# A change to a kernel

A Trainium2 kernel in Tile. Each change is traced through the code before it is run; then its result is given, and at the end why.

## The inputs

From the reference program:

~~~python
D_MODEL = 1024
BATCH = 1
SEQ = 1024
DEPTH = 1
HEAD_DIM = 64
RET_HEADS = 8
ATTN_HEADS = 8
ATTN_KV_HEADS = 2
ATTN_GROUP = ATTN_HEADS // ATTN_KV_HEADS
RET_WIDTH = RET_HEADS * HEAD_DIM
ATTN_WIDTH = ATTN_HEADS * HEAD_DIM
KV_WIDTH = ATTN_KV_HEADS * HEAD_DIM
MIX_WIDTH = RET_WIDTH + ATTN_WIDTH
IN_PROJ_WIDTH = 4 * RET_WIDTH + ATTN_WIDTH + 2 * KV_WIDTH
CHUNK = 128
WINDOW = 128
BLOCK = 128
PLE_DIM = 256
FFN_HIDDEN = ((8 * D_MODEL + 767) // 768) * 256
ALPHA = (2.0 * DEPTH) ** 0.25
BETA = (8.0 * DEPTH) ** -0.25
LN_EPS = 1e-5
GN_EPS = 1e-5
NEG_INF = -1e30
kernel_name = "hybrid_retention_swa_deepnorm_encoder"
_drawn_inputs = setup_inputs
def setup_inputs(seed: int = 0) -> dict:
    key = jax.random.key(seed)
    ks = jax.random.split(key, 18)
    nrm = lambda k, shape, scale: jax.random.normal(k, shape, jnp.float32) * scale
    base_log2 = -5.0 - jnp.arange(RET_HEADS, dtype=jnp.float32)
    return {
        "x": nrm(ks[0], (BATCH, SEQ, D_MODEL), 1.0),
        "p": nrm(ks[1], (DEPTH, BATCH, SEQ, PLE_DIM), 1.0),
        "w_in": nrm(ks[2], (DEPTH, D_MODEL, IN_PROJ_WIDTH), D_MODEL ** -0.5),
        "ret_decay_fwd": base_log2[None] + nrm(ks[3], (DEPTH, RET_HEADS), 0.1),
        "ret_decay_bwd": base_log2[None] + nrm(ks[4], (DEPTH, RET_HEADS), 0.1),
        "ret_gn_gain": 1.0 + nrm(ks[5], (DEPTH, RET_WIDTH), 0.02),
        "attn_sink": nrm(ks[6], (DEPTH, ATTN_HEADS), 0.5),
        "w_out": nrm(ks[7], (DEPTH, MIX_WIDTH, D_MODEL), BETA * MIX_WIDTH ** -0.5),
        "ln1_gain": 1.0 + nrm(ks[8], (DEPTH, D_MODEL), 0.02),
        "ln1_bias": nrm(ks[9], (DEPTH, D_MODEL), 0.02),
        "w_ffn_gate": nrm(ks[10], (DEPTH, D_MODEL, FFN_HIDDEN), D_MODEL ** -0.5),
        "w_ffn_up": nrm(ks[11], (DEPTH, D_MODEL, FFN_HIDDEN), D_MODEL ** -0.5),
        "w_ffn_down": nrm(ks[12], (DEPTH, FFN_HIDDEN, D_MODEL), BETA * FFN_HIDDEN ** -0.5),
        "w_ple_proj": nrm(ks[13], (DEPTH, PLE_DIM, D_MODEL), BETA * PLE_DIM ** -0.5),
        "w_ple_gate": nrm(ks[14], (DEPTH, D_MODEL, D_MODEL), D_MODEL ** -0.5),
        "ln2_gain": 1.0 + nrm(ks[15], (DEPTH, D_MODEL), 0.02),
        "ln2_bias": nrm(ks[16], (DEPTH, D_MODEL), 0.02),
    }
def setup_inputs(seed=0):
    import zlib
    import numpy as np
    out = dict(_drawn_inputs(seed))
    spreads = {}
    factors = {'ret_gn_gain': 8.0,
     'attn_sink': 8.0,
     'ln1_gain': 2.96,
     'ln1_bias': 2.809,
     'ln2_gain': 2.864,
     'ln2_bias': 2.858}
    for name, (base, spread) in spreads.items():
        noise = np.random.default_rng([zlib.crc32(name.encode()), seed]).standard_normal(out[name].shape)
        drawn = base * np.exp(spread * noise) if base else spread * noise
        out[name] = __import__('jax').numpy.asarray(drawn.astype(out[name].dtype))
    for name, factor in factors.items():
        out[name] = (out[name] * factor).astype(out[name].dtype)
    return out
~~~

## The kernel

This version passes the check below.

~~~python
import concourse.bass as bass
import concourse.tile as tile
from concourse import mybir
F32 = mybir.dt.float32
F32R = mybir.dt.float32r
AF = mybir.ActivationFunctionType
ALU = mybir.AluOpType
AX = mybir.AxisListType
PSUM = bass.MemoryType.PSUM
P = 128
S = 1024
D = 1024
KT = D // P
NT = S // P
HF = 512
NPAIR = 4
HID = 2816
NHID = HID // P
ALPHA = 2.0 ** 0.25
EPS = 1e-5
NKT = 3 * P
WARM = 7
NSC = 4
C_ID, C_DP, C_DN, C_MF, C_MB, C_BD = 0, 128, 256, 384, 512, 640
C_QF, C_QB, C_BASE = 768, 896, 1024
C_KF, C_KB, C_MH, C_TWO = 1408, 1409, 1410, 1411
C_W = 1412
def layer(tc, xT, xn, w_first, w_mt, w_rv, w_out, w_pg, w_pe, pT, w_gu, w_dn,
          consts, dec_b, dec_c, sink, gng, lnp, out):
    nc = tc.nc
    act, dve, pool, pe, sp = nc.scalar, nc.vector, nc.gpsimd, nc.tensor, nc.sync
    import contextlib
    es = contextlib.ExitStack()
    ent = es.enter_context
    cp = ent(tc.tile_pool(name="cp", bufs=1))
    big = ent(tc.tile_pool(name="big", bufs=1))
    wp = ent(tc.tile_pool(name="wp", bufs=4))
    ps = ent(tc.tile_pool(name="ps", bufs=2, space=PSUM))
    uid = [0]
    def nm(s):
        uid[0] += 1
        return f"{s}{uid[0]}"
    def bank(tag, shape=(P, HF)):
        return ps.tile(list(shape), F32, tag=tag, bufs=NB[tag], name=nm("b" + tag))
    NB = {"mm": 2, "s": 2, "t": 2, "o": 2}
    ring = [t for k in range(4) for t in NB if k < NB[t]]
    rot = [0]
    def anybank(shape=(P, HF)):
        rot[0] += 1
        return bank(ring[rot[0] % 8], shape)
    def split(raw, hi, lo):
        act.activation(hi, raw, AF.Copy)
        dve.tensor_tensor(lo, raw, hi.bitcast(F32), ALU.subtract)
    def mm3(o, lh, ll, rh, rl, start, stop):
        pe.matmul(o, lh, rh, start=start, stop=False)
        pe.matmul(o, lh, rl, start=False, stop=False)
        pe.matmul(o, ll, rh, start=False, stop=stop)
    last = {}
    def cmm(key, *args, **kw):
        ins = pe.matmul(*args, **kw)
        if key in last:
            tc.add_manual_dep(ins.ins, last[key], mybir.DependencyInfo(
                mybir.DependencyClass.NoSync, mybir.DependencyReason.DATA), reason="accumulation order")
        last[key] = ins.ins.name
    def rawt(w):
        return wp.tile([P, w], F32, tag="raw", bufs=2, name=nm("raw"))
    def unit(src, pl=None, tag="w", cut=1):
        r = rawt(HF)
        sp.dma_start(r, src)
        t = (pl or wp).tile([P, 2, HF], F32R, tag=tag, bufs=4, name=nm("w"))
        split(r, t[:, 0, :], t[:, 1, :])
        return t
    def unit2(src, pl=None, tag="w"):
        r = rawt(2 * HF)
        sp.dma_start(r, src)
        ts = []
        for i in range(2):
            t = (pl or wp).tile([P, 2, HF], F32R, tag=tag, bufs=4, name=nm("w"))
            split(r[:, i * HF:(i + 1) * HF], t[:, 0, :], t[:, 1, :])
            ts.append(t)
        return ts
    def big8(tag):
        return big.tile([P, 2, S], F32R, tag=tag, bufs=4, name=nm("H"))
    bp = es.enter_context(contextlib.ExitStack())
    bpool = bp.enter_context(tc.tile_pool(name="bp", bufs=1))
    def bt(shape, tag, bufs=None, dt=F32):
        return bpool.tile(list(shape), dt, tag=tag, bufs=bufs, name=nm(tag))
    zero = bt([P, HF], "sq", 2, mybir.dt.bfloat16)
    pool.memset(zero, 0.0)
    zb = bank("o")
    for _ in range(WARM):
        pe.matmul(zb, zero[:, :P], zero, start=True, stop=True)
    xr4 = bt([P, 4, S], "rv")
    xraw = [xr4[:, k, :] for k in range(4)] + [bt([P, S], t) for t in ("pt", "qq", "av")] + [bt([P, S], "rkq", 3)]
    xs = []
    st = {}
    for (m, h), t in zip([(m, h) for m in range(4) for h in range(2)], [t for t in ("mm", "t", "s", "o") for _ in range(NB[t])]):
        st[m, h] = bank(t)
    wf = []
    for kt in range(KT):
        r = xraw[kt]
        xt = big8(f"H{kt // 4}")
        if kt == 0:
            w0 = rawt(2 * HF)
            sp.dma_start(w0[:, :HF], w_first[0][:, :HF])
            for h in range(2):
                sl = slice(h * HF, (h + 1) * HF)
                sp.dma_start(r[:, sl], xT[kt][:, sl])
            sp.dma_start(w0[:, HF:], w_first[0][:, HF:])
            def first_w(j):
                wt_ = wp.tile([P, 2, HF], F32R, tag="w", bufs=4, name=nm("w"))
                wr = w0[:, j * HF:(j + 1) * HF]
                dve.tensor_copy(wt_[:, 0, :], wr)
                dve.tensor_tensor(wt_[:, 1, :], wr, wt_[:, 0, :].bitcast(F32), ALU.subtract)
                return wt_
            wf = [first_w(0)]
        else:
            if kt % 2 == 0:
                wf = unit2(w_first[kt // 2])
            sp.dma_start(r, xT[kt])
        if kt == 1:
            wf.append(first_w(1))
        w = wf[kt % 2]
        for h in range(2):
            sl = slice(h * HF, (h + 1) * HF)
            split(r[:, sl], xt[:, 0, sl], xt[:, 1, sl])
        xs.append(xt)
        for m, h in ([(m, h) for m in range(4) for h in range(2)] if kt else [(m, h) for h in range(2) for m in range(4)]):
            sl = slice(h * HF, (h + 1) * HF)
            mm3(st[m, h], w[:, 0, m * P:(m + 1) * P], w[:, 1, m * P:(m + 1) * P],
                xt[:, 0, sl], xt[:, 1, sl], kt == 0, kt == KT - 1)
    cst = cp.tile([P, C_W], F32, name="cst")
    sp.dma_start(cst, consts)
    ident = cst[:, C_ID:C_ID + P]
    skb = cp.tile([P, 8], F32, name="skb")
    sp.dma_start(skb, sink.partition_broadcast(P))
    gn = cp.tile([P, 4], F32, name="gn")
    sp.dma_start(gn, gng)
    rr = cp.tile([P, 24], F32, name="rr")
    sp.dma_start(rr[:, 0:16], dec_b.partition_broadcast(P))
    for h in range(2):
        sp.dma_start(rr[64 * h:64 * h + 64, 16:24], dec_c[h].partition_broadcast(64))
    lt = cp.tile([P, 4, 24], F32, name="lt")
    t_, u_, d_, m_ = (lt[:, i, :] for i in range(4))
    pool.tensor_tensor(t_, cst[:, C_TWO:C_TWO + 1].to_broadcast([P, 24]), rr, ALU.pow)
    dve.tensor_scalar(u_, t_, -1.0, 1.0, ALU.mult, ALU.add)
    act.activation(rr, u_, AF.Ln)
    dve.tensor_scalar(d_, u_, 1.0, None, ALU.subtract)
    dve.tensor_scalar(m_, d_, 0.0, None, ALU.is_equal)
    dve.tensor_tensor(d_, d_, m_, ALU.subtract)
    dve.tensor_tensor(rr, rr, m_, ALU.subtract)
    dve.reciprocal(m_, d_)
    dve.tensor_tensor(rr, rr, m_, ALU.mult)
    lg = cp.tile([P, 24], F32, name="lg")
    dve.scalar_tensor_tensor(lg, rr, -1.0, t_, ALU.mult, ALU.mult)
    kd = cp.tile([P, 2, 8], F32, name="kd")
    act.activation(kd[:, 0, :], lg[:, 0:8], AF.Exp, scale=cst[:, C_KF:C_KF + 1])
    act.activation(kd[:, 1, :], lg[:, 8:16], AF.Exp, scale=cst[:, C_KB:C_KB + 1])
    cd = cp.tile([P, 8], F32, name="cd")
    act.activation(cd, lg[:, 16:24], AF.Exp, scale=float(P))
    def slope(i, g):
        return 2.0 ** -(i + 4 * g + 1)
    def ev_rk(b, rk, h):
        act.activation(rk[:, h * HF:(h + 1) * HF], b, AF.Copy, scale=0.125)
    def ev_rq(b, rq, h):
        dve.tensor_copy(rq[:, h * HF:(h + 1) * HF], b)
    def ev_aq(b, qs, h, i):
        sl = slice(h * HF, (h + 1) * HF)
        for g in range(2):
            sc_ = 0.125 / slope(i, g)
            a = slice(64 * g, 64 * g + 64)
            z = slice(64 * (1 - g), 64 * (1 - g) + 64)
            act.activation(qs[g][a, sl], b[a], AF.Copy, scale=sc_)
            dve.scalar_tensor_tensor(qs[g][z, sl], b[a], sc_, qs[g][a, sl].bitcast(F32), ALU.mult, ALU.subtract)
    def new_pair():
        return (bt([P, S], "rkq", 3), bt([P, S], "rkq", 3),
                [bt([P, S], "aq", 3, F32R) for _ in range(2)])
    pairs = [new_pair()]
    k1 = [bt([P, S], f"k1{g}", dt=F32R) for g in range(2)]
    klo = bt([P, S], "klo", dt=F32R)
    for h in range(2):
        ev_rk(st[0, h], pairs[0][0], h)
        ev_rq(st[1, h], pairs[0][1], h)
    for h in range(2):
        sl = slice(h * HF, (h + 1) * HF)
        b = st[2, h]
        for g in range(2):
            a = slice(64 * g, 64 * g + 64)
            z = slice(64 * (1 - g), 64 * (1 - g) + 64)
            act.activation(k1[g][a, sl], b[a], AF.Copy)
            dve.tensor_tensor(klo[a, sl], b[a], k1[g][a, sl].bitcast(F32), ALU.subtract)
            act.activation(k1[g][z, sl], b[a], AF.Copy)
    for h in range(2):
        ev_aq(st[3, h], pairs[0][2], h, 0)
    queue = []
    def take(k):
        for _ in range(min(k, len(queue))):
            queue.pop(0)()
    def mtile(idx, evac):
        hold = {}
        def load():
            hold["w"] = unit2(w_mt[idx])
        def step(h, kt):
            if kt == 0:
                hold["b"] = bank("mm")
            b, w = hold["b"], hold["w"][kt // 4]
            c = slice((kt % 4) * P, (kt % 4 + 1) * P)
            sl = slice(h * HF, (h + 1) * HF)
            mm3(b, w[:, 0, c], w[:, 1, c], xs[kt][:, 0, sl], xs[kt][:, 1, sl], kt == 0, kt == KT - 1)
            if kt == KT - 1:
                evac(b, h)
        return load, [lambda h=h, kt=kt: step(h, kt) for h in range(2) for kt in range(KT)]
    def enqueue(tiles):
        tiles[0][0]()
        for n, (load, steps) in enumerate(tiles):
            if n + 1 < len(tiles):
                nxt, first = tiles[n + 1][0], steps[0]
                def both(nxt=nxt, first=first):
                    nxt()
                    first()
                steps = [both] + steps[1:]
            queue.extend(steps)
    av = bt([P, NT, P], "av")
    avt = []
    def ev_av(b, h):
        tmp = bt([P, HF], "ym", 2)
        dve.tensor_copy(tmp, b)
        avt.append(tmp)
    def av_turn(h):
        tb = bank("t", (P, 4, P))
        for j in range(4):
            pe.transpose(tb[:, j, :], avt[h][:, j * P:(j + 1) * P], ident)
        act.activation(av[:, 4 * h:4 * h + 4, :], tb, AF.Copy)
    rv = bt([P, NT, HF], "rv")
    def proj_rv():
        wr = []
        def load():
            for kt in range(KT):
                r = rawt(HF)
                sp.dma_start(r, w_rv[kt])
                t = big.tile([P, 2, HF], F32R, tag="A", bufs=8, name=nm("A")) if kt < 6 else \
                    bt([P, 2, HF], ("pt", "qq")[kt - 6], dt=F32R)
                split(r, t[:, 0, :], t[:, 1, :])
                wr.append(t)
        hold = {}
        def step(t, kt):
            if kt == 0:
                hold["b"] = bank("mm")
            b = hold["b"]
            c = slice(t * P, (t + 1) * P)
            mm3(b, xs[kt][:, 0, c], xs[kt][:, 1, c], wr[kt][:, 0, :], wr[kt][:, 1, :], kt == 0, kt == KT - 1)
            if kt == KT - 1:
                if t % 2:
                    dve.tensor_copy(rv[:, t, :], b)
                else:
                    act.activation(rv[:, t, :], b, AF.Copy)
        return load, [lambda t=t, kt=kt: step(t, kt) for t in range(NT) for kt in range(KT)]
    class Retention:
        def __init__(self, i, y):
            self.i, self.y = i, y
            self.rk, self.rq, _ = pairs[i]
            self.A = [bt([P, NT - 1, P], f"kv{d}") for d in range(2)]
            self.kdec, self.pt, self.qq, self.ym = {}, {}, {}, {}
            self.qd = bt([P, 2, P], "qd")
            for d, c in ((0, C_QF), (1, C_QB)):
                act.activation(self.qd[:, d, :], cst[:, c:c + P], AF.Exp, scale=lg[:, 16 + 4 * d + i:17 + 4 * d + i])
            self.dt = bt([P, 2, P], "dt")
            for h in range(2):
                e = bt([P, 2, P], "sq", 2)
                act.activation(e[:, 0, :], cst[:, C_DP:C_DP + P], AF.Exp, scale=lg[:, 2 * i + h:2 * i + h + 1])
                act.activation(e[:, 1, :], cst[:, C_DN:C_DN + P], AF.Exp, scale=lg[:, 8 + 2 * i + h:9 + 2 * i + h])
                pool.tensor_tensor(e, e, cst[:, C_MF:C_MF + 2 * P].rearrange("p (a b) -> p a b", a=2), ALU.mult)
                pool.tensor_tensor(self.dt[:, h, :], e[:, 0, :], e[:, 1, :], ALU.add)
        def keys(self, q):
            i = self.i
            tb = bank("t", (P, 2, P))
            for j in range(2):
                n = 2 * q + j
                pe.transpose(tb[:, j, :], self.rk[:, n * P:(n + 1) * P], ident)
            kdec = self.kdec[q] = bt([P, 2, 2, P], "kdec")
            for d in range(2):
                dve.tensor_tensor(
                    kdec[:, d].rearrange("p n (h e) -> p n h e", h=2),
                    tb.rearrange("p n (h e) -> p n h e", h=2),
                    kd[:, d, 2 * i:2 * i + 2].unsqueeze(1).unsqueeze(3).to_broadcast([P, 2, 2, 64]),
                    ALU.mult)
        def kv(self, q):
            b = bank("t", (P, 2, 2, P))
            js = [[j for j in range(2) if 2 * q + j != (7, 0)[d]] for d in range(2)]
            for d in range(2):
                for j in js[d]:
                    pe.matmul(b[:, d, j, :], self.kdec[q][:, d, j, :], rv[:, 2 * q + j, self.i * P:(self.i + 1) * P],
                              start=True, stop=True)
            for d in range(2):
                j0, j1 = js[d][0], js[d][-1] + 1
                dve.tensor_tensor(self.A[d][:, 2 * q + j0 - d:2 * q + j1 - d, :], b[:, d, j0:j1, :],
                                  cst[:, C_BD:C_BD + P].unsqueeze(1).to_broadcast([P, j1 - j0, P]), ALU.mult)
        def scan(self):
            i, A = self.i, self.A
            for n in range(1, 7):
                dve.scalar_tensor_tensor(A[0][:, n, :], A[0][:, n - 1, :], cd[:, i:i + 1], A[0][:, n, :],
                                         ALU.mult, ALU.add)
                k = 6 - n
                dve.scalar_tensor_tensor(A[1][:, k, :], A[1][:, k + 1, :], cd[:, 4 + i:5 + i], A[1][:, k, :],
                                         ALU.mult, ALU.add)
        def scores(self, hh):
            pt = self.pt[hh] = bt([P, 2, 4, P], "pt")
            for h in range(2):
                b = bank("s", (P, 4, P))
                for j in range(4):
                    c = slice((4 * hh + j) * P, (4 * hh + j + 1) * P)
                    pe.matmul(b[:, j, :], self.rk[64 * h:64 * h + 64, c], self.rq[64 * h:64 * h + 64, c],
                              start=True, stop=True)
                dve.tensor_tensor(pt[:, h], b, self.dt[:, h, :].unsqueeze(1).to_broadcast([P, 4, P]), ALU.mult)
            qq = self.qq[hh] = bt([P, 2, 4, P], "qq")
            for d in range(2):
                dve.tensor_tensor(qq[:, d], self.rq[:, hh * HF:(hh + 1) * HF].rearrange("p (n c) -> p n c", n=4),
                                  self.qd[:, d, :].unsqueeze(1).to_broadcast([P, 4, P]), ALU.mult)
        def out(self, hh, js):
            i = self.i
            if js[0] == 0:
                self.o = bank("o", (P, 4, P))
            o, pt, qq = self.o, self.pt[hh], self.qq[hh]
            for j in js:
                n = 4 * hh + j
                cr = [(qq[:, d, j, :], self.A[d][:, (n - 1, n)[d], :]) for d in range(2) if n != (0, 7)[d]]
                def inner(h, start, stop):
                    e = slice(64 * h, 64 * h + 64)
                    pe.matmul(o[:, j, e], pt[:, h, j, :], rv[:, n, i * P + 64 * h:i * P + 64 * h + 64],
                              start=start, stop=stop)
                if len(cr) == 2:
                    pe.matmul(o[:, j, :], *cr[0], start=True, stop=False)
                    inner(0, False, False)
                    inner(1, False, False)
                    pe.matmul(o[:, j, :], *cr[1], start=False, stop=True)
                else:
                    for h in range(2):
                        e = slice(64 * h, 64 * h + 64)
                        pe.matmul(o[:, j, e], cr[0][0], cr[0][1][:, e], start=True, stop=False)
                        inner(h, False, True)
        def norm(self, hh):
            o = self.o
            og = o.rearrange("p n (h e) -> p (n h) e", h=2)
            sm = bt([P, 3, 8], "sm", 2)
            dve.tensor_reduce(sm[:, 0, :], og, AX.X, ALU.add, negate=True)
            ym = self.ym[hh] = bt([P, 8, 64], "ym", 2)
            dve.scalar_tensor_tensor(ym, sm[:, 0, :].unsqueeze(2).to_broadcast([P, 8, 64]), 1.0 / 64, og,
                                     ALU.mult, ALU.add)
            sq = bt([P, 8, 64], "sq", 2)
            act.activation(sq, ym, AF.Square)
            dve.tensor_reduce(sm[:, 1, :], sq, AX.X, ALU.add)
            dve.tensor_scalar(sm[:, 1, :], sm[:, 1, :], 1.0 / 64, EPS, ALU.mult, ALU.add)
            pool.tensor_tensor(sm[:, 2, :], sm[:, 1, :], cst[:, C_MH:C_MH + 1].to_broadcast([P, 8]), ALU.pow)
            dve.tensor_tensor(ym, ym, sm[:, 2, :].unsqueeze(2).to_broadcast([P, 8, 64]), ALU.mult)
        def turn(self, hh):
            ymf = self.ym[hh].rearrange("p (n h) e -> p n (h e)", h=2)
            tb = bank("t", (P, 4, P))
            for j in range(4):
                pe.transpose(tb[:, j, :], ymf[:, j, :], ident)
            act.activation(self.y[:, hh * HF:(hh + 1) * HF].rearrange("p (n c) -> p n c", n=4), tb, AF.Copy,
                           scale=gn[:, self.i:self.i + 1])
    def span(n):
        return max(n - 1, 0), min(n + 2, NT)
    class Attention:
        def __init__(self, i, y):
            self.i, self.y, self.qs = i, y, pairs[i][2]
            self.st, self.sc, self.pt, self.o, self.rb = {}, {}, {}, {}, {}
        def scores(self, n):
            i, qs = self.i, self.qs
            hh, j = divmod(n, 4)
            if j == 0:
                self.st[hh] = bt([P, 4, 4, 2], "st", 2)
            st_ = self.st[hh]
            lo, hi = span(n)
            nk = (hi - lo) * P
            tc0 = C_BASE + (lo - n + 1) * P
            qc = slice(n * P, (n + 1) * P)
            sc = self.sc[n] = [bt([P, NKT + 4], "sc", NSC) for _ in range(2)]
            for g in range(2):
                pool.tensor_copy(sc[g][:, nk:nk + 1], skb[:, 2 * i + g:2 * i + g + 1])
            for g in range(2):
                a = slice(64 * g, 64 * g + 64)
                b = bank("s")
                pe.matmul(b[:, :nk], qs[g][:, qc], k1[g][:, lo * P:hi * P], start=True, stop=False)
                pe.matmul(b[:, :nk], qs[g][a, qc], klo[a, lo * P:hi * P], start=False, stop=True)
                dve.tensor_tensor_reduce(sc[g][:, :nk], cst[:, tc0:tc0 + nk], b[:, :nk], slope(i, g),
                                         skb[:, 2 * i + g:2 * i + g + 1], ALU.add, ALU.max, st_[:, 0, j, g:g + 1])
            dve.tensor_scalar(st_[:, 1, j, :], st_[:, 0, j, :], -1.0, None, ALU.mult)
            for g in range(2):
                act.activation(sc[g][:, :nk + 1], sc[g][:, :nk + 1], AF.Exp, bias=st_[:, 1, j, g:g + 1],
                               accum_out=st_[:, 2, j, g:g + 1])
        def turn(self, n):
            lo, hi = span(n)
            self.pt[n] = []
            for g in range(2):
                tb = bank("t", (P, 4, P))
                for kb in range(hi - lo):
                    pe.transpose(tb[:, kb, :], self.sc[n][g][:, kb * P:(kb + 1) * P], ident)
                p_ = bt([P, 3, P], "ptr", 4)
                act.activation(p_[:, :hi - lo, :], tb[:, :hi - lo, :], AF.Copy)
                self.pt[n].append(p_)
        def values(self, n):
            hh, j = divmod(n, 4)
            lo, hi = span(n)
            if j == 0:
                self.o[hh] = bank("o", (P, 4, P))
            for kb in range(hi - lo):
                for g in range(2):
                    pe.matmul(self.o[hh][64 * g:64 * g + 64, j, :], av[:, lo + kb, 64 * g:64 * g + 64],
                              self.pt[n][g][:, kb, :], start=kb == 0, stop=kb == hi - lo - 1)
            if j == 3:
                act.activation(self.half(hh), self.o[hh], AF.Copy)
                st_ = self.st[hh]
                dve.reciprocal(st_[:, 3], st_[:, 2])
                rb = self.rb[hh] = bt([P, 4, 2, 64], "sq", 2)
                pool.tensor_copy(rb, st_[:, 3].unsqueeze(3).to_broadcast([P, 4, 2, 64]))
        def half(self, hh):
            return self.y[:, hh * HF:(hh + 1) * HF].rearrange("p (n c) -> p n c", n=4)
        def divide(self, hh):
            tb = bank("t", (P, 4, P))
            for j in range(4):
                pe.transpose(tb[:, j, :], self.rb[hh][:, j].rearrange("p g e -> p (g e)"), ident)
            dve.tensor_tensor(self.half(hh), self.half(hh), tb, ALU.mult)
    ys = [None] * 8
    def ytile(k):
        ys[k] = big.tile([P, S], F32, tag="A", bufs=8, name=nm("y"))
        return ys[k]
    def project(i):
        hold = {}
        def get(k):
            if k not in hold:
                if k < 2:
                    hold[k] = bt([P, S], "rkq", 3)
                else:
                    hold[k] = [bt([P, S], "aq", 3, F32R) for _ in range(2)]
                if len(hold) == 3:
                    pairs.append((hold[0], hold[1], hold[2]))
            return hold[k]
        return [mtile(3 * i - 2, lambda b, h: ev_rk(b, get(0), h)),
                mtile(3 * i - 1, lambda b, h: ev_rq(b, get(1), h)),
                mtile(3 * i, lambda b, h: ev_aq(b, get(2), h, i))]
    def gate(i):
        def f(b, h):
            s = bt([P, HF], "sq", 2)
            sl = slice(h * HF, (h + 1) * HF)
            act.activation(s, b, AF.Silu)
            dve.tensor_tensor(ys[2 * i][:, sl], ys[2 * i][:, sl], s, ALU.mult)
        return mtile(10 + i, f)
    def run(steps, total):
        shares = steps.count(None)
        done = n = 0
        for f in steps:
            if f is None:
                n += 1
                take(total * n // shares - done)
                done = total * n // shares
            else:
                f[0](*f[1:])
    F = None
    with tc.manual_schedule(engines={mybir.EngineType.PE}):
        enqueue([mtile(0, ev_av), proj_rv(), *project(1), *project(2), gate(0), *project(3), gate(1), gate(2), gate(3)])
        a = Attention(0, ytile(1))
        sco, trn, val, div = (lambda n: (a.scores, n)), (lambda n: (a.turn, n)), (lambda n: (a.values, n)), (lambda n: (a.divide, n))
        run([F, sco(0), F, sco(1), F], 16)
        run([F, (av_turn, 0), trn(0), F, (av_turn, 1), sco(2), F, val(0), trn(1), F, sco(3), F, val(1), trn(2), F, sco(4), F,
             val(2), trn(3), F, sco(5), F, val(3), trn(4), F, sco(6), div(0), F, val(4), trn(5), F, sco(7), F, val(5), trn(6), F,
             val(6), trn(7), F, val(7), F], 64)
        r = Retention(0, ytile(0))
        K, C, N = (lambda q: (r.keys, q)), (lambda q: (r.kv, q)), (lambda q: (r.norm, q))
        Q, X = (lambda q: (r.scores, q)), (lambda q: (r.turn, q))
        Y = lambda hh, k: (r.out, hh, (2 * k, 2 * k + 1))
        run([K(0), F, C(0), K(1), F, div(1), C(1), K(2), F, Q(0), C(2), K(3), F, C(3), (r.scan,), F, F, F,
             Y(0, 0), F, Y(0, 1), N(0), F, Q(1), F, F, Y(1, 0), F, Y(1, 1), N(1), F, F], 48)
        for i in range(1, NPAIR):
            D1, X0, X1 = div(1), X(0), X(1)
            r = Retention(i, ytile(2 * i))
            a = Attention(i, ytile(2 * i + 1))
            run(([D1] if i > 1 else []) + [
                K(0), F, X0, C(0), K(1), F, X1, C(1), K(2), sco(0), F, C(2), K(3), sco(1), F, Q(0), C(3), (r.scan,), F,
                trn(0), sco(2), F, trn(1), val(0), F, sco(3), trn(2), F, val(1), Y(0, 0), F, sco(4), Y(0, 1), N(0), F, trn(3), val(2), F,
                sco(5), F, trn(4), val(3), F, sco(6), Q(1), F, trn(5), div(0), val(4), F, sco(7), F, Y(1, 0), trn(6), F, Y(1, 1), N(1),
                val(5), F, trn(7), F, val(6), F, val(7)], (48, 64, 32)[i - 1])
        run([F, div(1), X(0), F, X(1), F, F], 16)
    bp.close()
    cpool = ent(tc.tile_pool(name="cpool", bufs=1, reuse_waits="tile"))
    def ct(shape, tag, bufs=None, dt=F32):
        return cpool.tile(list(shape), dt, tag=tag, bufs=bufs, name=nm(tag))
    order = [0, 1, 2, 3, 4, 5, 7, 6]
    yT = []
    for n, k in enumerate(order):
        t = big8(f"H{n // 4}")
        split(ys[k], t[:, 0, :], t[:, 1, :])
        yT.append(t)
    def load_ln(k):
        r = []
        for j in range(2):
            g = ct([P, D], "ln", 2)
            sp.dma_start(g, lnp[2 * k + j].partition_broadcast(P))
            r.append(g)
        return r
    accs, stts = [], []
    def load_x(t):
        if t == 2:
            xr = [ct([P, HF], "sg", 2) for _ in range(2)]
        else:
            r = rawt(D)
            xr = [r[:, h * HF:(h + 1) * HF] for h in range(2)]
        for h in range(2):
            sp.dma_start(xr[h], xn[t, h])
        return xr
    def zpart(t, h, b, xr):
        dve.scalar_tensor_tensor(accs[t][:, h * HF:(h + 1) * HF], xr[h], ALPHA, b, ALU.mult, ALU.add)
        ln_stats(t, h)
    def ln_stats(t, h):
        dve.bn_stats(stts[t][:, 6 * h:6 * h + 6], accs[t][:, h * HF:(h + 1) * HF])
    def ln_rstd(t):
        stt = stts[t]
        dve.bn_aggr(stt[:, 12:14], stt[:, 0:12])
        dve.tensor_scalar(stt[:, 14:15], stt[:, 13:14], EPS, None, ALU.add)
        pool.tensor_tensor(stt[:, 15:16], stt[:, 14:15], cst[:, C_MH:C_MH + 1], ALU.pow)
    def ln1_apply(t):
        stt = stts[t]
        ln_rstd(t)
        dve.scalar_tensor_tensor(accs[t], accs[t], stt[:, 12:13], ln1[0], ALU.subtract, ALU.mult)
        dve.scalar_tensor_tensor(accs[t], accs[t], stt[:, 15:16], ln1[1], ALU.mult, ALU.add)
    hT = [None, None]
    def to_hT(t):
        hh = hT[t // 4]
        tt = slice((t % 4) * P, (t % 4 + 1) * P)
        for q in range(2):
            tb = anybank((P, 4, P))
            for j in range(4):
                k = 4 * q + j
                pe.transpose(tb[:, j, :], accs[t][:, k * P:(k + 1) * P], ident)
            act.activation(hh[:, 0, 4 * q:4 * q + 4, tt], tb, AF.Copy)
            dve.tensor_tensor(hh[:, 1, 4 * q:4 * q + 4, tt], tb, hh[:, 0, 4 * q:4 * q + 4, tt].bitcast(F32), ALU.subtract)
        act.activation(accs[t], accs[t], AF.Copy, scale=ALPHA)
    wo = []
    for kt in range(4):
        wo.append(unit2(w_out[kt], *((wp, "w") if kt < 2 else (cpool, "u"))))
    wbig = ct([P, 4, 2, 2, HF], "h1", dt=F32R)
    for kt in range(4):
        r = rawt(2 * HF)
        sp.dma_start(r, w_out[4 + kt])
        for j in range(2):
            split(r[:, j * HF:(j + 1) * HF], wbig[:, kt, j, 0, :], wbig[:, kt, j, 1, :])
        wo.append([wbig[:, kt, j] for j in range(2)])
    def outp(b, t, h, kt):
        c = slice(t * P, (t + 1) * P)
        w = wo[kt][h]
        mm3(b, yT[kt][:, 0, c], yT[kt][:, 1, c], w[:, 0, :], w[:, 1, :], kt == 0, kt == KT - 1)
    def new_acc():
        accs.append(big.tile([P, D], F32, tag="A", bufs=8, name=nm("acc")))
        stts.append(ct([P, 16], "stt", 8))
    bs = {(t, h): bank(ring[2 * t + h]) for t in range(4) for h in range(2)}
    for kt in range(KT):
        for t in range(4):
            for h in range(2):
                outp(bs[t, h], t, h, kt)
    ln1 = load_ln(0)
    for t in range(4):
        new_acc()
        xr = load_x(t)
        for h in range(2):
            zpart(t, h, bs[t, h], xr)
    hT[0] = ct([P, 2, KT, HF], "h0", dt=F32R)
    for t in range(4, NT):
        new_acc()
        bb = [anybank() for _ in range(2)]
        for kt in range(KT):
            for h in range(2):
                outp(bb[h], t, h, kt)
        ln1_apply(t - 4)
        to_hT(t - 4)
        xr = load_x(t)
        for h in range(2):
            zpart(t, h, bb[h], xr)
    for t in range(4, NT):
        ln1_apply(t)
    hT[1] = ct([P, 2, KT, HF], "h1", dt=F32R)
    for t in range(4, NT):
        to_hT(t)
    def ple(h):
        sl = slice(h * HF, (h + 1) * HF)
        wpg = []
        for k in range(4):
            wpg += unit2(w_pg[h, k], *((wp, "w") if k % 2 == 0 else (cpool, "u")))
        wpe = big8("H1")
        r = ct([P, D], "ln", 2)
        sp.dma_start(r, w_pe[h])
        split(r, wpe[:, 0, :], wpe[:, 1, :])
        for t in range(NT):
            r = ct([P, 2 * P], "pr", 2)
            sp.dma_start(r, pT[t])
            pt = ct([P, 2, 2 * P], "p", 1, F32R)
            split(r, pt[:, 0, :], pt[:, 1, :])
            hh = hT[t // 4]
            tt = slice((t % 4) * P, (t % 4 + 1) * P)
            b2 = anybank()
            for k in range(2):
                c = slice(k * P, (k + 1) * P)
                mm3(b2, pt[:, 0, c], pt[:, 1, c], wpe[:, 0, k * HF:(k + 1) * HF], wpe[:, 1, k * HF:(k + 1) * HF], k == 0, k == 1)
            b = anybank()
            for kt in range(KT):
                w = wpg[kt]
                mm3(b, hh[:, 0, kt, tt], hh[:, 1, kt, tt], w[:, 0, :], w[:, 1, :], kt == 0, kt == KT - 1)
            sg = ct([P, HF], "sg", 2)
            act.activation(sg, b, AF.Sigmoid)
            dve.tensor_tensor(sg, sg, b2, ALU.mult)
            dve.tensor_tensor(accs[t][:, sl], accs[t][:, sl], sg, ALU.add)
    groups = [list(range(2 * g, 2 * g + 2)) for g in range(9)] + [list(range(18, 22))]
    def gate_up(j):
        wg = unit2(w_gu[j, 0])
        wu = unit2(w_gu[j, 1], cpool, "u")
        at = big8("H0")
        for h in range(2):
            sl = slice(h * HF, (h + 1) * HF)
            bb = []
            for w in (wg, wu):
                b = anybank()
                for kt in range(KT):
                    c = slice((kt % 4) * P, (kt % 4 + 1) * P)
                    wk = w[kt // 4]
                    mm3(b, wk[:, 0, c], wk[:, 1, c], hT[h][:, 0, kt, :], hT[h][:, 1, kt, :], kt == 0, kt == KT - 1)
                bb.append(b)
            sg = ct([P, HF], "sg", 2)
            act.activation(sg, bb[0], AF.Silu)
            dve.tensor_tensor(sg, sg, bb[1], ALU.mult)
            split(sg, at[:, 0, sl], at[:, 1, sl])
        return at
    def down_w(j):
        r = ct([P, D], "ln", 2)
        sp.dma_start(r, w_dn[j])
        t = big8("H1")
        split(r, t[:, 0, :], t[:, 1, :])
        return t
    def down_mm(ats, wds, t, h):
        n = len(ats)
        c = slice(t * P, (t + 1) * P)
        sl = slice(h * HF, (h + 1) * HF)
        b = anybank()
        for k in range(n):
            mm3(b, ats[k][:, 0, c], ats[k][:, 1, c], wds[k][:, 0, sl], wds[k][:, 1, sl], k == 0, k == n - 1)
        dve.tensor_tensor(accs[t][:, sl], accs[t][:, sl], b, ALU.add)
    def down(ats, wds):
        for t in range(NT):
            for h in range(2):
                down_mm(ats, wds, t, h)
    def down_last(ats, wds):
        def half(t, h):
            return accs[t][:, h * HF:(h + 1) * HF]
        def gain(t, h):
            dve.tensor_tensor(half(t, h), half(t, h), ln2[0][:, h * HF:(h + 1) * HF], ALU.mult)
        def bias(t, h):
            pool.tensor_tensor(half(t, h), half(t, h), ln2[1][:, h * HF:(h + 1) * HF], ALU.add)
            sp.dma_start(out[t][:, h * HF:(h + 1) * HF], half(t, h))
        with tc.manual_schedule(engines={mybir.EngineType.DVE, mybir.EngineType.Pool}):
            for t in range(NT):
                end = t == NT - 1
                stt = stts[t]
                down_mm(ats, wds, t, 0)
                ln_stats(t, 0)
                if t:
                    gain(t - 1, 0)
                    bias(t - 1, 0)
                    if end:
                        gain(t - 1, 1)
                down_mm(ats, wds, t, 1)
                ln_stats(t, 1)
                ln_rstd(t)
                if not end:
                    dve.tensor_scalar(stt[:, 0:1], stt[:, 12:13], -1.0, None, ALU.mult)
                    pool.tensor_tensor(stt[:, 1:2], stt[:, 0:1], stt[:, 15:16], ALU.mult)
                    for h in range(2):
                        act.activation(half(t, h), half(t, h), AF.Identity, bias=stt[:, 1:2], scale=stt[:, 15:16])
                    if t:
                        gain(t - 1, 1)
                if t:
                    bias(t - 1, 1)
            hs = [slice(h * HF, (h + 1) * HF) for h in range(2)]
            for h in range(2):
                dve.scalar_tensor_tensor(half(t, h), half(t, h), stt[:, 12:13], ln2[0][:, hs[h]], ALU.subtract, ALU.mult)
            for h in range(2):
                dve.scalar_tensor_tensor(half(t, h), half(t, h), stt[:, 15:16], ln2[1][:, hs[h]], ALU.mult, ALU.add)
                act.dma_start(out[t][:, hs[h]], half(t, h))
    prev = None
    for g, grp in enumerate(groups):
        ats = [gate_up(j) for j in grp]
        if prev is not None:
            down(*prev)
        prev = (ats, [down_w(j) for j in grp])
        if g == 0:
            ple(0)
        elif g == 1:
            ple(1)
    ln2 = load_ln(1)
    down_last(*prev)
    es.close()
def const_table():
    import numpy as np
    c = np.zeros((P, C_W), np.float32)
    s = np.arange(P, dtype=np.float32)[:, None]
    k = np.arange(P, dtype=np.float32)[None, :]
    c[:, C_ID:C_ID + P] = np.eye(P)
    c[:, C_DP:C_DP + P] = np.maximum(k - s, 0)
    c[:, C_DN:C_DN + P] = np.maximum(s - k, 0)
    c[:, C_MF:C_MF + P] = k >= s
    c[:, C_MB:C_MB + P] = k <= s
    c[:, C_BD:C_BD + P] = (k // 64) == (s // 64)
    c[:, C_QF:C_QF + P] = k + 1
    c[:, C_QB:C_QB + P] = P - k
    d = np.abs(np.arange(NKT, dtype=np.float32)[None, :] - P - s)
    c[:, C_BASE:C_BASE + NKT] = np.where(d <= P, -d, np.float32(-1e33))
    c[:, C_KF] = P - 1 - s[:, 0]
    c[:, C_KB] = s[:, 0]
    c[:, C_MH] = -0.5
    c[:, C_TWO] = 2.0
    return c
def kernel(**inputs):
    import numpy as np
    import concourse.bacc as bacc
    from concourse.bass_utils import run_bass_kernel_spmd
    a = {k: np.asarray(v) for k, v in inputs.items()}
    w = a["w_in"][0]
    RQ, RK, RV, RG, AQ, AK, AV = 0, 512, 1024, 1536, 2048, 2560, 2688
    def cols(c, n=P):
        return w[:, c:c + n]
    def aqt(i):
        return np.concatenate([cols(AQ + 64 * i, 64), cols(AQ + 64 * (4 + i), 64)], axis=1)
    def mt(m):
        return m.reshape(KT, P, P).transpose(1, 0, 2).reshape(P, KT * P)
    x = a["x"][0]
    wo = a["w_out"][0]
    rows = []
    for i in range(4):
        rows.append(wo[i * P:(i + 1) * P])
        rows.append(np.concatenate([wo[512 + 64 * i:576 + 64 * i], wo[768 + 64 * i:832 + 64 * i]], axis=0))
    mts = [mt(cols(AV))]
    for i in range(1, 4):
        mts += [mt(cols(RK + i * P)), mt(cols(RQ + i * P)), mt(aqt(i))]
    mts += [mt(cols(RG + i * P)) for i in range(4)]
    wg, wu = a["w_ffn_gate"][0], a["w_ffn_up"][0]
    df, db = a["ret_decay_fwd"][0], a["ret_decay_bwd"][0]
    sk = a["attn_sink"][0]
    arrays = {
        "xT": x.T.reshape(KT, P, S),
        "xn": x.reshape(NT, P, 2, HF).transpose(0, 2, 1, 3),
        "w_first": np.concatenate([cols(RK), cols(RQ), cols(AK), aqt(0)], axis=1).reshape(4, 2, P, HF).transpose(0, 2, 1, 3).reshape(4, P, 2 * HF),
        "w_mt": np.stack(mts),
        "w_rv": cols(RV, 512).reshape(KT, P, HF),
        "w_out": np.stack([rows[k] for k in (0, 1, 2, 3, 4, 5, 7, 6)]),
        "w_pg": a["w_ple_gate"][0].reshape(4, 2, P, 2, HF).transpose(3, 0, 2, 1, 4).reshape(2, 4, P, 2 * HF),
        "w_pe": a["w_ple_proj"][0].reshape(2, P, 2, HF).transpose(2, 1, 0, 3).reshape(2, P, 2 * HF),
        "pT": a["p"][0, 0].reshape(NT, P, 2, P).transpose(0, 3, 2, 1).reshape(NT, P, 2 * P),
        "w_gu": np.stack([np.stack([mt(wg[:, j * P:(j + 1) * P]), mt(wu[:, j * P:(j + 1) * P])]) for j in range(NHID)]),
        "w_dn": a["w_ffn_down"][0].reshape(NHID, P, D),
        "consts": const_table(),
        "dec_b": np.concatenate([df, db]),
        "dec_c": np.stack([np.concatenate([df[h::2], db[h::2]]) for h in range(2)]),
        "sink": np.stack([sk[:4], sk[4:]], axis=1).reshape(8),
        "gng": a["ret_gn_gain"][0].reshape(4, P).T,
        "lnp": np.concatenate([a["ln1_gain"], a["ln1_bias"], a["ln2_gain"], a["ln2_bias"]], axis=0),
    }
    nc = bacc.Bacc("TRN2", target_bir_lowering=False, num_devices=1, dynamic_dma_scratch_size=1024)
    feed, args = {}, {}
    for k, v in arrays.items():
        v = np.ascontiguousarray(v)
        feed["in_" + k] = v
        args[k] = nc.dram_tensor("in_" + k, v.shape, mybir.dt.from_np(v.dtype), kind="ExternalInput").ap()
    args["out"] = nc.dram_tensor("out_y", (NT, P, D), F32, kind="ExternalOutput").ap()
    with tile.TileContext(nc) as tc:
        layer(tc, **args)
    r = run_bass_kernel_spmd(nc, [feed], core_ids=[0])
    return r.results[0]["out_y"].reshape(1, S, D)
~~~

## The check

Each version is built for the chip and then run in the instruction-level simulator with its race detector on. The run must end, and the outputs must be finite and agree with the reference within bounds. A version can fail by a data race, a semaphore race, a deadlock, NaN or inf, wrong values, a read of memory that it has not written, or a refusal by the build. The simulator fills memory that was never written with NaN and refuses most reads of bytes that still belong to an earlier tile. Tile gives a tile its slot at its first write; tiles of one tag take their slots in the order in which the code first writes them, while other ready work may be reordered; a deadlock over slots is found when the kernel is built. The race detector takes semaphore waits and drains, with what follows from them, as order. Queue order serves between TensorE's matmuls and transposes, except in the row-tile case below; on another engine it does not order a compute instruction's write after an earlier compute instruction's read, whatever the distance. It also counts as data races, when nothing orders them, two engines on one PSUM bank and 32-partition quadrant, reads included; two matmuls from different row tiles of one tiling mode into one bank and quadrant; and two Pool instructions in which different Q7 cores both read or both write the same 16 partitions, the cores being counted from each operand's start partition. A wait on an engine's compute instruction covers its earlier compute instructions. Most reads of SBUF or PSUM bytes last written under another tensor's name are refused, padding included.

## Change 1, to the kernel above

~~~diff
--- before.py
+++ after.py
@@ -94,7 +94,7 @@
     xraw = [xr4[:, k, :] for k in range(4)] + [bt([P, S], t) for t in ("pt", "qq", "av")] + [bt([P, S], "rkq", 3)]
     xs = []
     st = {}
-    for (m, h), t in zip([(m, h) for m in range(4) for h in range(2)], [t for t in ("mm", "t", "s", "o") for _ in range(NB[t])]):
+    for (m, h), t in zip([(m, h) for m in range(4) for h in range(2)], [t for t in ("mm", "s", "t", "o") for _ in range(NB[t])]):
         st[m, h] = bank(t)
     wf = []
     for kt in range(KT):
@@ -179,11 +179,10 @@
     k1 = [bt([P, S], f"k1{g}", dt=F32R) for g in range(2)]
     klo = bt([P, S], "klo", dt=F32R)
     for h in range(2):
-        ev_rk(st[0, h], pairs[0][0], h)
-        ev_rq(st[1, h], pairs[0][1], h)
+        ev_aq(st[0, h], pairs[0][2], h, 0)
     for h in range(2):
         sl = slice(h * HF, (h + 1) * HF)
-        b = st[2, h]
+        b = st[1, h]
         for g in range(2):
             a = slice(64 * g, 64 * g + 64)
             z = slice(64 * (1 - g), 64 * (1 - g) + 64)
@@ -191,7 +190,8 @@
             dve.tensor_tensor(klo[a, sl], b[a], k1[g][a, sl].bitcast(F32), ALU.subtract)
             act.activation(k1[g][z, sl], b[a], AF.Copy)
     for h in range(2):
-        ev_aq(st[3, h], pairs[0][2], h, 0)
+        ev_rk(st[2, h], pairs[0][0], h)
+        ev_rq(st[3, h], pairs[0][1], h)
     queue = []
     def take(k):
         for _ in range(min(k, len(queue))):
@@ -458,7 +458,7 @@
                 f[0](*f[1:])
     F = None
     with tc.manual_schedule(engines={mybir.EngineType.PE}):
-        enqueue([mtile(0, ev_av), proj_rv(), *project(1), *project(2), gate(0), *project(3), gate(1), gate(2), gate(3)])
+        enqueue([mtile(0, ev_av), proj_rv(), *project(1), *project(2), *project(3), gate(0), gate(1), gate(2), gate(3)])
         a = Attention(0, ytile(1))
         sco, trn, val, div = (lambda n: (a.scores, n)), (lambda n: (a.turn, n)), (lambda n: (a.values, n)), (lambda n: (a.divide, n))
         run([F, sco(0), F, sco(1), F], 16)
@@ -475,11 +475,11 @@
             D1, X0, X1 = div(1), X(0), X(1)
             r = Retention(i, ytile(2 * i))
             a = Attention(i, ytile(2 * i + 1))
-            run(([D1] if i > 1 else []) + [
-                K(0), F, X0, C(0), K(1), F, X1, C(1), K(2), sco(0), F, C(2), K(3), sco(1), F, Q(0), C(3), (r.scan,), F,
-                trn(0), sco(2), F, trn(1), val(0), F, sco(3), trn(2), F, val(1), Y(0, 0), F, sco(4), Y(0, 1), N(0), F, trn(3), val(2), F,
-                sco(5), F, trn(4), val(3), F, sco(6), Q(1), F, trn(5), div(0), val(4), F, sco(7), F, Y(1, 0), trn(6), F, Y(1, 1), N(1),
-                val(5), F, trn(7), F, val(6), F, val(7)], (48, 64, 32)[i - 1])
+            run([K(0), F, Q(0), F, X0, C(0), K(1), F, X1, F, C(1), K(2), sco(0)] + ([D1] if i > 1 else []) + [
+                F, C(2), K(3), sco(1), F, trn(0), C(3), (r.scan,), F, sco(2), F, trn(1), val(0), F,
+                sco(3), F, trn(2), val(1), F, sco(4), F, trn(3), val(2), F, Y(0, 0), F, sco(5), trn(4), F,
+                Y(0, 1), N(0), F, val(3), sco(6), F, trn(5), Q(1), F, val(4), div(0), F, sco(7), F, trn(6), Y(1, 0), F,
+                val(5), Y(1, 1), N(1), F, trn(7), F, val(6), F, val(7)], 48)
         run([F, div(1), X(0), F, X(1), F, F], 16)
     bp.close()
     cpool = ent(tc.tile_pool(name="cpool", bufs=1, reuse_waits="tile"))
@@ -745,7 +745,7 @@
     arrays = {
         "xT": x.T.reshape(KT, P, S),
         "xn": x.reshape(NT, P, 2, HF).transpose(0, 2, 1, 3),
-        "w_first": np.concatenate([cols(RK), cols(RQ), cols(AK), aqt(0)], axis=1).reshape(4, 2, P, HF).transpose(0, 2, 1, 3).reshape(4, P, 2 * HF),
+        "w_first": np.concatenate([aqt(0), cols(AK), cols(RK), cols(RQ)], axis=1).reshape(4, 2, P, HF).transpose(0, 2, 1, 3).reshape(4, P, 2 * HF),
         "w_mt": np.stack(mts),
         "w_rv": cols(RV, 512).reshape(KT, P, HF),
         "w_out": np.stack([rows[k] for k in (0, 1, 2, 3, 4, 5, 7, 6)]),
~~~

### Trace

1. The hunks, in order.
- Hunk 1: the eight opening banks take tags in the order mm, s, t, o, so `st[1,*]` sits in "s" and `st[2,*]` in "t".
- Hunks 2 and 3: evacuation order becomes `ev_aq(st[0,h])`, attention keys from `st[1,h]`, then `ev_rk(st[2,h])`, `ev_rq(st[3,h])`. Tags "aq", "k10", "k11", "klo", "rkq".
- Hunk 4: `*project(3)` moves ahead of `gate(0)` in the queue. This touches "rkq" (3 slots), "aq" (3 slots), "mm" and `ys[0]`.
- Hunk 5: a new step order for pairs 1 to 3, with 48 queue steps on every trip in place of (48, 64, 32). `Q(0)` comes earlier and `D1` later.
- Hunk 6: the columns of `w_first` become aqt(0), AK, RK, RQ.

2. Does the weight order match the evacuations? `mm3(st[m, h], w[:, 0, m * P:(m + 1) * P], ...)` gives m=0 aqt(0), m=1 AK, m=2 RK, m=3 RQ. The readers are `ev_aq(st[0, h]`, `b = st[1, h]`, `ev_rk(st[2, h]`, `ev_rq(st[3, h]`. All four agree. Each tag still supplies two banks, and every bank is evacuated before the manual schedule begins. In "rkq", `xraw[7]` takes the first slot and rk0, rq0 the other two, rk0 written first.

3. Queue positions. Each `mtile` has 16 steps and `proj_rv` has 64.
- av 0–15, rv 16–79.
- rk1 80–95, rq1 96–111, aq1 112–127.
- rk2 128–143, rq2 144–159, aq2 160–175.
- rk3 176–191, rq3 192–207, aq3 208–223.
- gate0 224–239, gate1 240–255, gate2 256–271, gate3 272–287.

The runs consume 16, 64, 48, then 48 three times, then 16: a total of 288, equal to the queue. Trip i=1 takes 128–175, trip 2 takes 176–223, trip 3 takes 224–271 (gate0 to gate2), and the last run takes gate3. `pairs[2]` is appended at step 167, inside trip 1, and `pairs[3]` at step 215, inside trip 2, so `pairs[i]` exists when `Retention(i, ...)` is built.

4. Shares in the new list. The F count is 4 before `D1` and 21 after, 25 in all, so after the n-th F the steps taken are 48n//25: 1, 3, 5, 7, 9, 11, 13, 15, 17, 19, 21, 23, 24, 26, 28, 30, 32, 34, 36, 38, 40, 42, 44, 46, 48.

5. "rkq" slots on trip 1. On entry rk1 and rq1 hold two slots, and the third was freed by rq0, whose last read was `Q(1)` of the previous run. rk2 is first written at local step 7 (count 8, at F5) and takes that free slot. rq2 is first written at local step 23 (count 24), which is F13. It needs the slot of rk1 or rq1. Both are read last in `scores(1)`:
`pe.matmul(b[:, j, :], self.rk[64 * h:64 * h + 64, c], self.rq[...])`.
Placing the F marks in the list:
- F12 follows `trn(2), val(1)`, F13 follows `sco(4)`, and F14 follows `trn(3), val(2)`.
- F15 follows `Y(0,0)`, F16 follows `sco(5), trn(4)`, and F17 follows `Y(0,1), N(0)`.
- F18 follows `val(3), sco(6)`, and then come `trn(5), Q(1)`, F19.

So the copy `dve.tensor_copy(rq[...], b)` for rq2, h=0 is coded at F13 but cannot get a slot until the matmuls of `Q(1)`, after F18, have run.

6. Can TensorE reach `Q(1)` while that copy is held? `tc.manual_schedule(engines={PE})` pins TensorE's order only, so VectorE may run other ready work. "mm" has 2 banks. Bank X holds rq2 h=0, unevacuated. rq2 h=1 starts at local step 24 (count 25, F14) in bank Y. Its last step is local 31 (count 32, F17), and its evacuation writes the same slotless rq2 tile. The next tile, aq2 h=0, begins at local step 32 (count 33), which falls in F18 (steps 32 to 34). There `hold["b"] = bank("mm")` needs a third "mm" bank, and X and Y are both held by rq2.

The cycle runs as follows. The aq2 matmul at F18 needs an "mm" bank, which needs `ev_rq` for rq2. That copy needs an "rkq" slot, which needs the release of rk1 or rq1. The release needs the matmuls of `Q(1)`, which stand behind the F18 matmuls in the fixed TensorE order. The tag is declared `bt([P, S], "rkq", 3)`, and rk1, rq1, rk2 fill it. No fourth slot exists, so the cycle is closed.

7. Cross-check against the passing list, to test the reasoning. It has 20 F marks and 48 steps on trip 1, so 48n//20 steps after the n-th. `Q(1)` stands after F12, at count 28. rq2 h=0 is evacuated at count 24 (F10), also before `Q(1)`, but the third "mm" request (count 33) comes at F14, count 33, after `Q(1)`. The held copy is released in time there. On its trip 2 (64 steps, gate0 first) rq3 h=0 ends at count 40 (F13, 41), after `Q(1)`. The old order therefore never stacks both banks ahead of `Q(1)`, and the new one does, by one share: F17 ends at exactly 32 and F18 crosses it before `trn(5), Q(1)`.

8. Recount of the second part, since one share decides it: F5; `C(2), K(3), sco(1)`, F6; `trn(0), C(3), scan`, F7; `sco(2)`, F8; `trn(1), val(0)`, F9; `sco(3)`, F10; `trn(2), val(1)`, F11; `sco(4)`, F12; `trn(3), val(2)`, F13; `Y(0,0)`, F14; `sco(5), trn(4)`, F15; `Y(0,1), N(0)`, F16; `val(3), sco(6)`, F17; `trn(5), Q(1)`, F18; `val(4), div(0)`, F19; `sco(7)`, F20; `trn(6), Y(1,0)`, F21; `val(5), Y(1,1), N(1)`, F22; `trn(7)`, F23; `val(6)`, F24; `val(7)`. This corrects steps 4 to 6: there are 24 shares, 2 steps each, and `Q(1)` follows F17, at count 34. The third "mm" request is count 33, the first step of F17 (F16 ends at 32). It still stands ahead of `Q(1)` on TensorE, with rq2 h=0 ending at F12 and h=1 at F16. The cycle of step 6 holds under the corrected count, and trip 2 repeats it with rq3.

9. Remaining places. The early `Q(0)` writes "pt" and "qq" (one slot each) after the previous pair's `Y(1,1)`, which is earlier in the code. "ym": X0 and X1 precede `N(0)`, so two slots suffice. gate0 to gate2 on trip 3 read `ys[0]`, `ys[2]`, `ys[4]`. gate2 starts at count 33 and ends its first half at count 40, well after X0 and X1 for pair 2 at the head of that trip. The "sq" tile `rb` is held until the later `D1`, while the second slot serves the `e` tiles in turn.

10. Forecast. The data mapping is consistent and no unwritten read turns up. The slot cycle between "mm", "rkq" and the pinned TensorE order on trip 1 holds on every schedule, and slot deadlocks are found at build, before any run. The expected result is a deadlock.

Verdict before the run: it deadlocks (chance of passing: 5 in 100).

### Result

The version deadlocked.

~~~text
DeadlockException: Deadlock detected!
Tile rkq279_1719 (needed by I-1720, InstTensorCopy from kernel.py::166) is waiting for a slot of tag 'rkq' of pool 'bp' (bufs=3); all of that tag's slots are held by rkq173_1121, rkq187_1229, rkq231_1492.
Tile sc316_1912 (needed by I-1914, InstTensorCopy from kernel.py::380) is waiting for a slot of tag 'sc' of pool 'bp' (bufs=4); all of that tag's slots are held by sc286_1761, sc287_1762, sc298_1829, sc299_1830.
Tile w347_2063 (needed by I-2064, InstActivation from kernel.py::52) is waiting for a slot of tag 'w' of pool 'wp' (bufs=4); all of that tag's slots are held by w263_1639, w264_1642, w303_1846, w304_1849.
Tile bmm305_1852 (needed by I-1853, InstMatmult from kernel.py::55) is waiting for a slot of tag 'mm' of pool 'ps' (bufs=2); all of that tag's slots are held by bmm265_1645, bmm284_1739.
Tile qd468_2688 (needed by I-2689, InstActivation from kernel.py::266) is waiting for a slot of tag 'qd' of pool 'bp' (bufs=1); all of that tag's slots are held by qd339_2040.
Tile raw431_2492 (needed by I-2493, InstDMACopy from kernel.py::75) is waiting for a slot of tag 'raw' of pool 'wp' (bufs=2); all of that tag's slots are held by raw346_2061, raw391_2285.
If the tiles on a line above must be live at the same time, raise bufs= for their tag or give some of them another tag.
  line 771, in kernel: with tile.TileContext(nc) as tc:
~~~

## Trying a fix

Trace step 8 holds: `rkq279_1719` is rq2, blocked by rk1, rq1 and rk2 (`rkq173_1121`, `rkq187_1229`, `rkq231_1492`); `bmm305_1852` is the third "mm" request. `Q(1)` must precede F17 yet follow `Y(0, 1)`, which frees "pt"; exchanging it with `sco(6)` does both.

~~~diff
--- before.py
+++ after.py
@@ -479,5 +479,5 @@
                 F, C(2), K(3), sco(1), F, trn(0), C(3), (r.scan,), F, sco(2), F, trn(1), val(0), F,
                 sco(3), F, trn(2), val(1), F, sco(4), F, trn(3), val(2), F, Y(0, 0), F, sco(5), trn(4), F,
-                Y(0, 1), N(0), F, val(3), sco(6), F, trn(5), Q(1), F, val(4), div(0), F, sco(7), F, trn(6), Y(1, 0), F,
+                Y(0, 1), N(0), F, val(3), Q(1), F, trn(5), sco(6), F, val(4), div(0), F, sco(7), F, trn(6), Y(1, 0), F,
                 val(5), Y(1, 1), N(1), F, trn(7), F, val(6), F, val(7)], 48)
         run([F, div(1), X(0), F, X(1), F, F], 16)
~~~

`Q(1)` now stands at count 32, ahead of "mm" request 33, on trips 1 and 2 alike, so rk and rq free their slots before a third bank is needed. "pt" and "qq" are free after `Y(0, 1)`; `sco(6)` follows `trn(5)`, within four "sc" slots; aq2 is first evacuated at count 40, after `sco(7)`. The main risk is a second slot cycle on trip 3, where gates share "sq" with the later `D1`; the count shows none. Chance of passing: 87 in 100.

The patched version passed the check.

The pass confirms that the build closes no slot cycle on any trip, including the rq3 repeat and the "sq" sharing on trip 3; the patched version was not run on a chip. It cures the fault for the check, giving up `sco(6)` ahead of `trn(5)`. The cause's "must" for "follow `Y(0, 1)`" is false: `Q(1)`'s matmuls write "s" banks and can precede `Y(0, 1)`; only its "pt" and "qq" writes wait.

## Why change 1 failed

The rule comes from the code and the message: a tile gets its slot at its first write, and `tc.manual_schedule(engines={mybir.EngineType.PE})` fixes TensorE's order, so matmuls that free a slot cannot pass matmuls that wait on it.

The original kernel has the same allocations, but its `Q(1)` follows F13 of 20, at step 31, ahead of the third "mm" request at step 33.

On a chip. The build stops while the instructions are being ordered, so no program exists and nothing reaches a chip.

The trace in hindsight. Step 6 found the cycle; step 8 fixed its count and decided it. Step 4, "25 in all": 24. Step 5, "at F5", "F13", "after F18": F4, F12, after F17. Step 6, "falls in F18": F17. Step 8 corrected the total and the last three. Step 4's "21 after" is 20, so its list of step counts is wrong too; the F marks that step 5 places from "F12" to "F19" are each one too high, as step 8 shows; step 6's "count 25, F14" is F13 and "count 32, F17" is F16. Step 7 stayed uncorrected but for its last count: "`Q(1)` stands after F12, at count 28" is F13, count 31; rq3 h=0 ending "after `Q(1)`" is before it, the third "mm" request there being count 49 (F16); "F17 ends at exactly 32 and F18 crosses" is F16 and F17, as step 8 gives. Its "never stacks both banks ahead of `Q(1)`" is also false: in the old order rq2 h=1 takes the second bank at count 25, before `Q(1)` at count 31, and only the third request comes after `Q(1)`. The repeat with rq3 on trip 2 has no message of its own; the patched version moves `Q(1)` on that trip too, and it builds and passes.

To carry over. When steps are reordered under a pinned TensorE order, count for each tag where its last reader stands against the next allocation. A copy held for an SBUF slot keeps its PSUM bank, so check that the releasing matmuls come before the request that exceeds that bank tag's bufs.
